# Splitting six of the second tile's expert-row gathers into a 120-row part and an 8-row part, with staged indices

A Trainium2 kernel in raw Bass, reviewed for correctness before it was run.

## The reference

~~~python
import math
import jax, jax.numpy as jnp
from jax import lax
import numpy as np
D_MODEL = 1024
BATCH = 1
SEQ = 256
DEPTH = 1
HEAD_DIM = 64
N_HEADS_MOBA = 8
N_HEADS_FOX = 8
MOBA_WIDTH = N_HEADS_MOBA * HEAD_DIM
FOX_WIDTH = N_HEADS_FOX * HEAD_DIM
MIX_WIDTH = MOBA_WIDTH + FOX_WIDTH
IN_WIDTH = 3 * MOBA_WIDTH + 3 * FOX_WIDTH + N_HEADS_FOX
MOBA_BLOCK = 256
MOBA_TOPK = 3
MOBA_QCHUNK = 64
FOX_QBLOCK = 128
N_BUCKETS = 32
MAX_DISTANCE = 128
N_MEM = 256
XATTN_HEADS = 4
XATTN_HEAD_DIM = D_MODEL // XATTN_HEADS
PEER_HEADS = 8
PEER_NKEYS = 128
PEER_N_EXPERTS = PEER_NKEYS * PEER_NKEYS
PEER_TOPK = 16
PEER_DKEY = 128
PEER_TOKEN_CHUNK = 128
EPS = 1e-6
NEG_INF = -1e30
kernel_name = "hymba_moba_fox_peer_layer"
def rmsnorm(x, g):
    xf = x.astype(jnp.float32)
    y = xf * lax.rsqrt(jnp.mean(xf * xf, axis=-1, keepdims=True) + EPS)
    return (y * g.astype(jnp.float32)).astype(x.dtype)
def t5_bucket(dist):
    max_exact = N_BUCKETS // 2
    d = jnp.maximum(dist, 0)
    df = jnp.maximum(d, 1).astype(jnp.float32)
    large = max_exact + (jnp.log(df / max_exact) / math.log(MAX_DISTANCE / max_exact)
                         * (N_BUCKETS - max_exact)).astype(jnp.int32)
    large = jnp.minimum(large, N_BUCKETS - 1)
    return jnp.where(d < max_exact, d, large)
def moba_attention(q, k, v, rel_bias):
    B, S, H, Dh = q.shape
    scale = Dh ** -0.5
    pad = (-S) % MOBA_BLOCK
    kp = jnp.pad(k, ((0, 0), (0, pad), (0, 0), (0, 0)))
    vp = jnp.pad(v, ((0, 0), (0, pad), (0, 0), (0, 0)))
    nblk = (S + pad) // MOBA_BLOCK
    kk = min(MOBA_TOPK, nblk)
    kh = kp.reshape(B, nblk, MOBA_BLOCK, H, Dh).transpose(0, 3, 1, 2, 4)
    vh = vp.reshape(B, nblk, MOBA_BLOCK, H, Dh).transpose(0, 3, 1, 2, 4)
    kmean = jnp.mean(kh.astype(jnp.float32), axis=3).astype(q.dtype)
    nq = S // MOBA_QCHUNK
    qc = q.reshape(B * nq, MOBA_QCHUNK, H, Dh)
    b_idx = jnp.repeat(jnp.arange(B, dtype=jnp.int32), nq)
    c_idx = jnp.tile(jnp.arange(nq, dtype=jnp.int32), B)
    head_ix = jnp.arange(H)
    offs = jnp.arange(MOBA_BLOCK, dtype=jnp.int32)
    blk = jnp.arange(nblk, dtype=jnp.int32)
    def one_chunk(args):
        qb, b, c = args
        kb, vb, km = kh[b], vh[b], kmean[b]
        t = c * MOBA_QCHUNK + jnp.arange(MOBA_QCHUNK, dtype=jnp.int32)
        i = (c * MOBA_QCHUNK) // MOBA_BLOCK
        bs = jnp.einsum('qhd,hnd->qhn', qb, km).astype(jnp.float32)
        bs = jnp.where(blk[None, None, :] < i, bs, NEG_INF)
        _, sel = lax.top_k(bs, kk)
        sel_valid = jnp.arange(kk)[None, None, :] < i
        ks = kb[head_ix[None, :, None], sel]
        vs = vb[head_ix[None, :, None], sel]
        s_sel = jnp.einsum('qhd,qhrld->qhrl', qb, ks).astype(jnp.float32) * scale
        kpos_sel = sel[..., None] * MOBA_BLOCK + offs
        bias_sel = rel_bias[t5_bucket(t[:, None, None, None] - kpos_sel),
                            head_ix[None, :, None, None]].astype(jnp.float32)
        s_sel = jnp.where(sel_valid[..., None], s_sel + bias_sel, NEG_INF)
        ko = lax.dynamic_index_in_dim(kb, i, axis=1, keepdims=False)
        vo = lax.dynamic_index_in_dim(vb, i, axis=1, keepdims=False)
        s_own = jnp.einsum('qhd,hld->qhl', qb, ko).astype(jnp.float32) * scale
        dist_own = t[:, None] - (i * MOBA_BLOCK + offs)[None, :]
        bias_own = rel_bias[t5_bucket(dist_own)].astype(jnp.float32).transpose(0, 2, 1)
        s_own = jnp.where((dist_own >= 0)[:, None, :], s_own + bias_own, NEG_INF)
        qn = qb.shape[0]
        logits = jnp.concatenate([s_sel.reshape(qn, H, kk * MOBA_BLOCK), s_own], axis=-1)
        p = jax.nn.softmax(logits, axis=-1).astype(v.dtype)
        p_sel = p[..., :kk * MOBA_BLOCK].reshape(qn, H, kk, MOBA_BLOCK)
        p_own = p[..., kk * MOBA_BLOCK:]
        return (jnp.einsum('qhrl,qhrld->qhd', p_sel, vs)
                + jnp.einsum('qhl,hld->qhd', p_own, vo))
    out = lax.map(one_chunk, (qc, b_idx, c_idx))
    return out.reshape(B, S, H, Dh)
def forgetting_attention(q, k, v, f_logit):
    B, S, H, Dh = q.shape
    scale = Dh ** -0.5
    c = jnp.cumsum(jax.nn.log_sigmoid(f_logit.astype(jnp.float32)), axis=1)
    cT = c.transpose(0, 2, 1)
    nqb = S // FOX_QBLOCK
    qb = q.reshape(B, nqb, FOX_QBLOCK, H, Dh).transpose(1, 0, 2, 3, 4)
    cb = c.reshape(B, nqb, FOX_QBLOCK, H).transpose(1, 0, 3, 2)
    kpos = jnp.arange(S, dtype=jnp.int32)
    def one_block(args):
        qq, cq, j = args
        s = jnp.einsum('bqhd,bkhd->bhqk', qq, k).astype(jnp.float32) * scale
        decay = cq[..., None] - cT[:, :, None, :]
        tpos = j * FOX_QBLOCK + jnp.arange(FOX_QBLOCK, dtype=jnp.int32)
        mask = kpos[None, :] <= tpos[:, None]
        s = jnp.where(mask, s + decay, NEG_INF)
        p = jax.nn.softmax(s, axis=-1).astype(v.dtype)
        return jnp.einsum('bhqk,bkhd->bqhd', p, v)
    out = lax.map(one_block, (qb, cb, jnp.arange(nqb, dtype=jnp.int32)))
    return out.transpose(1, 0, 2, 3, 4).reshape(B, S, H, Dh)
def hybrid_mixer(h, w_in, b_forget, rel_bias, g_moba_out, g_fox_out, w_out):
    B, S, _ = h.shape
    proj = h @ w_in
    cuts = np.cumsum([MOBA_WIDTH] * 3 + [FOX_WIDTH] * 3).tolist()
    qm, km, vm, qf, kf, vf, fl = jnp.split(proj, cuts, axis=-1)
    hd = lambda a, n: a.reshape(B, S, n, HEAD_DIM)
    o_a = moba_attention(hd(qm, N_HEADS_MOBA), hd(km, N_HEADS_MOBA), hd(vm, N_HEADS_MOBA), rel_bias)
    o_b = forgetting_attention(hd(qf, N_HEADS_FOX), hd(kf, N_HEADS_FOX), hd(vf, N_HEADS_FOX),
                               fl + b_forget)
    o = jnp.concatenate([rmsnorm(o_a.reshape(B, S, MOBA_WIDTH), g_moba_out),
                         rmsnorm(o_b.reshape(B, S, FOX_WIDTH), g_fox_out)], axis=-1)
    return o @ w_out
def memory_cross_attention(h, mem_n, w_q, w_k, w_v, w_o):
    B, S, _ = h.shape
    M = mem_n.shape[1]
    q = (h @ w_q).reshape(B, S, XATTN_HEADS, XATTN_HEAD_DIM)
    k = (mem_n @ w_k).reshape(B, M, XATTN_HEADS, XATTN_HEAD_DIM)
    v = (mem_n @ w_v).reshape(B, M, XATTN_HEADS, XATTN_HEAD_DIM)
    s = jnp.einsum('bshd,bmhd->bhsm', q, k).astype(jnp.float32) * XATTN_HEAD_DIM ** -0.5
    p = jax.nn.softmax(s, axis=-1).astype(v.dtype)
    o = jnp.einsum('bhsm,bmhd->bshd', p, v).reshape(B, S, D_MODEL)
    return o @ w_o
def peer_ffn(h, w_query, sub_keys_1, sub_keys_2, expert_down, expert_up):
    B, S, D = h.shape
    T = B * S
    hc = h.reshape(T // PEER_TOKEN_CHUNK, PEER_TOKEN_CHUNK, D)
    half = PEER_DKEY // 2
    def one_chunk(xc):
        C = xc.shape[0]
        qr = (xc @ w_query).reshape(C, PEER_HEADS, 2, half)
        s1 = jnp.einsum('chd,hnd->chn', qr[:, :, 0], sub_keys_1).astype(jnp.float32)
        s2 = jnp.einsum('chd,hnd->chn', qr[:, :, 1], sub_keys_2).astype(jnp.float32)
        v1, i1 = lax.top_k(s1, PEER_TOPK)
        v2, i2 = lax.top_k(s2, PEER_TOPK)
        cand = (v1[..., :, None] + v2[..., None, :]).reshape(C, PEER_HEADS, PEER_TOPK * PEER_TOPK)
        cand_idx = (i1[..., :, None] * PEER_NKEYS + i2[..., None, :]).reshape(
            C, PEER_HEADS, PEER_TOPK * PEER_TOPK)
        top_s, pos = lax.top_k(cand, PEER_TOPK)
        eidx = jnp.take_along_axis(cand_idx, pos, axis=-1)
        g = jax.nn.softmax(top_s, axis=-1)
        u = expert_down[eidx]
        a = jax.nn.gelu(jnp.einsum('cd,chkd->chk', xc, u).astype(jnp.float32), approximate=False)
        vv = expert_up[eidx]
        return jnp.einsum('chk,chkd->cd', (g * a).astype(vv.dtype), vv)
    return lax.map(one_chunk, hc).reshape(B, S, D)
def setup_inputs(seed: int = 0) -> dict:
    key = jax.random.key(seed)
    ks = jax.random.split(key, 24)
    nrm = lambda k, shape, s: jax.random.normal(k, shape, jnp.float32) * s
    gain = lambda k, shape: 1.0 + 0.01 * jax.random.normal(k, shape, jnp.float32)
    L = DEPTH
    return {
        "x": nrm(ks[0], (BATCH, SEQ, D_MODEL), 1.0),
        "mem": nrm(ks[1], (BATCH, N_MEM, D_MODEL), 1.0),
        "norm_mix": gain(ks[2], (L, D_MODEL)),
        "w_in": nrm(ks[3], (L, D_MODEL, IN_WIDTH), D_MODEL ** -0.5),
        "b_forget": 2.0 + 0.1 * jax.random.normal(ks[4], (L, N_HEADS_FOX), jnp.float32),
        "rel_bias": nrm(ks[5], (N_BUCKETS, N_HEADS_MOBA), 0.5),
        "g_moba_out": gain(ks[6], (L, MOBA_WIDTH)),
        "g_fox_out": gain(ks[7], (L, FOX_WIDTH)),
        "w_out": nrm(ks[8], (L, MIX_WIDTH, D_MODEL), MIX_WIDTH ** -0.5),
        "norm_xattn": gain(ks[9], (L, D_MODEL)),
        "norm_mem": gain(ks[10], (L, D_MODEL)),
        "w_xq": nrm(ks[11], (L, D_MODEL, D_MODEL), D_MODEL ** -0.5),
        "w_xk": nrm(ks[12], (L, D_MODEL, D_MODEL), D_MODEL ** -0.5),
        "w_xv": nrm(ks[13], (L, D_MODEL, D_MODEL), D_MODEL ** -0.5),
        "w_xo": nrm(ks[14], (L, D_MODEL, D_MODEL), D_MODEL ** -0.5),
        "norm_ffn": gain(ks[15], (L, D_MODEL)),
        "w_peer_query": nrm(ks[16], (L, D_MODEL, PEER_HEADS * PEER_DKEY), D_MODEL ** -0.5),
        "peer_subkeys_1": nrm(ks[17], (L, PEER_HEADS, PEER_NKEYS, PEER_DKEY // 2), (PEER_DKEY // 2) ** -0.5),
        "peer_subkeys_2": nrm(ks[18], (L, PEER_HEADS, PEER_NKEYS, PEER_DKEY // 2), (PEER_DKEY // 2) ** -0.5),
        "peer_expert_down": nrm(ks[19], (L, PEER_N_EXPERTS, D_MODEL), D_MODEL ** -0.5),
        "peer_expert_up": nrm(ks[20], (L, PEER_N_EXPERTS, D_MODEL), PEER_HEADS ** -0.5),
        "norm_final": gain(ks[21], (D_MODEL,)),
    }
def reference(x, mem, norm_mix, w_in, b_forget, rel_bias, g_moba_out, g_fox_out, w_out,
              norm_xattn, norm_mem, w_xq, w_xk, w_xv, w_xo, norm_ffn, w_peer_query,
              peer_subkeys_1, peer_subkeys_2, peer_expert_down, peer_expert_up, norm_final):
    for l in range(DEPTH):
        h = rmsnorm(x, norm_mix[l])
        x = x + hybrid_mixer(h, w_in[l], b_forget[l], rel_bias, g_moba_out[l], g_fox_out[l], w_out[l])
        h = rmsnorm(x, norm_xattn[l])
        mem_n = rmsnorm(mem, norm_mem[l])
        x = x + memory_cross_attention(h, mem_n, w_xq[l], w_xk[l], w_xv[l], w_xo[l])
        h = rmsnorm(x, norm_ffn[l])
        x = x + peer_ffn(h, w_peer_query[l], peer_subkeys_1[l], peer_subkeys_2[l],
                         peer_expert_down[l], peer_expert_up[l])
    return rmsnorm(x, norm_final)
_drawn_inputs = setup_inputs
def setup_inputs(seed=0):
    import zlib
    import numpy as np
    out = dict(_drawn_inputs(seed))
    spreads = {}
    factors = {'norm_mix': 3.129,
     'g_moba_out': 5.164,
     'g_fox_out': 5.415,
     'norm_xattn': 8.0,
     'norm_mem': 8.0,
     'norm_ffn': 35.944,
     'norm_final': 30.019}
    for name, (base, spread) in spreads.items():
        noise = np.random.default_rng([zlib.crc32(name.encode()), seed]).standard_normal(out[name].shape)
        drawn = base * np.exp(spread * noise) if base else spread * noise
        out[name] = __import__('jax').numpy.asarray(drawn.astype(out[name].dtype))
    for name, factor in factors.items():
        out[name] = (out[name] * factor).astype(out[name].dtype)
    return out
~~~

## The kernel before

This version passed the check below.

Parts that the change does not touch are left out, as marked.

~~~python
import math
from contextlib import ExitStack
import numpy as np
import concourse.bass as bass
from concourse import mybir
P = 128
D = 1024
SEQ = 256
T = SEQ // P
M = 256
KC = D // P
HD = 64
NH = 8
BLK = 512
XH_N, XHD = 4, 256
PH, PK = 8, 16
NKEY = 128
N_BUCKETS, MAX_DISTANCE = 32, 128
EPS = 1e-6
NEG = -1e30
W_SLOTS = 6
MEM_SLOT = 5
HC = BLK // 2
NS = 6
NB = 2
RINGS = ((0, 6), (48, 8), (80, 10), (100, 12))
RING = RINGS[-1][1]
SIDE_END = 148
LAG = 4
SPT = PH * PK
FDIST = 384
def bucket_rows():
    max_exact = N_BUCKETS // 2
    rows = np.zeros((N_BUCKETS + 1, FDIST), np.float32)
    for m in range(FDIST):
        d = (SEQ - 1) - m
        if d < 0:
            rows[N_BUCKETS, m] = NEG
            continue
        b = d
        if d >= max_exact:
            b = min(max_exact + int(math.log(d / max_exact) / math.log(MAX_DISTANCE / max_exact)
                                    * (N_BUCKETS - max_exact)), N_BUCKETS - 1)
        rows[b, m] = 1.0
    return rows
def hybrid_layer(nc, A, out, bias_scratch):
    f32, i32, u32, f32r = mybir.dt.float32, mybir.dt.int32, mybir.dt.uint32, mybir.dt.float32r
    ALU, ACT, AX = mybir.AluOpType, mybir.ActivationFunctionType, mybir.AxisListType
    expert_rows = A["expert_rows"]
    blocks = []
    for name, cols in (("w_in", 6), ("w_xk", 2), ("w_xv", 2), ("w_out", 2), ("w_xq", 2), ("w_xo", 2)):
        blocks += [(name, b) for b in range(cols)]
    SLOT = dict(zip(blocks, (0, 1, 2, 3, 4, 0, 1, 2, 3, 4, 0, 1, 2, 3, 4, MEM_SLOT)))
    NTH = {key: [k for k in blocks if SLOT[k] == SLOT[key]].index(key) + 1 for key in blocks}
    BEFORE = {key: [k for k in blocks if SLOT[k] == SLOT[key]][NTH[key] - 2] for key in blocks if NTH[key] > 1}
    halves = [(name, b, i) for name, b in blocks if name in ("w_xk", "w_xv", "w_in") for i in range(2)]
    HN = {key: q for q, key in enumerate(halves)}
# ... lines 58 to 64 left out
    def high(q):
        return [("high", q, 0)] if q < len(halves) else []
    def low(q):
        return [("low", q, 0)] if q < len(halves) else []
    def pair(name, t, p):
        return [(name, t, 2 * p), (name, t, 2 * p + 1)] if p < NH else []
    def whole_pair(t, p, between=()):
        return pair("PT", t, p) + pair("S", t, p + 1) + list(between) + pair("O", t, p)
    W_HALVES = 12
# ... lines 74 to 82 left out
    for q in range(W_HALVES):
        early, late = beside.get(q, ([], []))
        main += [half_job(q)] + (high(q + 2) + early + low(q + 2) + late if q < W_HALVES - 1 else [])
    fill = sum([quarters(*half_job(q)) for q in range(W_HALVES, len(halves) - 1)], [])
    main += pair("S", 0, 0) + high(W_HALVES + 1)
    late = low(W_HALVES + 1)
    for p in range(NH):
        now = fill[:4 - p % 2]
        fill = fill[len(now):]
        main += now[:2] + pair("PT", 0, p) + pair("S", 0, p + 1)
        for st in now[:2]:
# ... lines 94 to 105 left out
    wout, xq = [quarters("wout", 0, b) for b in range(2)], [quarters("xq", 0, b) for b in range(2)]
    last = quarters(*half_job(len(halves) - 1))
    main += wout[0][:2] + pair("S", 1, 0) + wout[1][:2] + [("o_scale", 0, 1), ("oT", 0, 1)]
    main += whole_pair(1, 0, wout[0][2:3]) + wout[0][3:] + whole_pair(1, 1, wout[1][2:3]) + wout[1][3:]
# ... lines 110 to 133 left out
              (111, ("sc", 1, 0)), (112, ("sc", 1, 1)), ((130, 132, 135, 137), ("wq", 1, 1)),
              (141, ("sc", 1, 2)), (142, ("sc", 1, 3))]
    HURRIED = (("wq_next", 0, 0), ("sc_next", 0, 0), ("sc_next", 0, 1), ("wq", 0, 0), ("sc", 0, 0), ("sc", 0, 1))
    OWN = ("root_x", "rstd_x", "xnorm", "square_p", "root_p", "rstd_p")
    def after_slot(n, products):
        own = []
        for i, (at, st) in enumerate(slots):
            if products and isinstance(at, tuple):
                own += [(i, st + (part,)) for part, when in enumerate(at) if when == n]
            elif products:
                own += [(i, st + (None,))] if at == n else []
            else:
                last = at[-1] if isinstance(at, tuple) else at
                own += [(i, st)] if (last if st[0] in OWN else last + (1 if st in HURRIED else LAG)) == n else []
        own.sort(key=lambda e: (e[1][0] in ("xPT",), e[0]))
        return [st for _, st in own]
    def buffer(n):
        since, size = [r for r in RINGS if r[0] <= n][-1]
        return (n - since) % size
    def users(n):
        return [m for m in range(n) if buffer(m) == buffer(n)]
    FREED_BY = {2: ("wout", 1, 1), 4: ("wout", 1, 0), 6: ("xq", 1, 1), 8: ("xO", 1, XH_N - 1), 10: ("xo", 1, 1)}
    def block_heads(name, t, b):
        if name.endswith("_first"):
            return range(1)
        if name.endswith("_next"):
            return range(1, 2)
        return range(2 if t == 0 and b == 0 else 4 * b, 4 * b + 4)
    TOP = ("keys", "key places", "keys out", "more keys", "more key places", "candidates", "sums", "sum places",
           "sums out", "more sums", "more sum places", "pairs", "ones", "picks", "experts", "gates")
    top_at = {}
    for H in range(1, T * PH):
        for j, part in enumerate(TOP):
            if H in (1, PH):
                n = (4 if H == 1 else SPT - 11) + j // 2
            elif H in (2, 4, PH + 1, PH + 2):
                n = {2: 13, 4: 41, PH + 1: SPT - 3, PH + 2: SPT + 9}[H] + 3 * j // 4
            else:
                n = (H - 1) * PK - (7 if H < 4 else 10) + j
            top_at.setdefault(n, []).append((part, H))
    def whole(steps, part):
        return [st[:3] for st in steps if len(st) == 3 or st[3] in (None, part)]
    ordered = whole(main + [st for n in range(SIDE_END) for st in after_slot(n, True)], 0)
    late_query = [("wq", 1, 1), ("sc", 1, 2), ("sc", 1, 3)]
# ... lines 178 to 184 left out
    MN = {key: n for n, key in enumerate(m_jobs)}
    VN = {key: n for n, key in enumerate(v_jobs)}
    AN = {key: n for n, key in enumerate(a_jobs)}
    ctx = ExitStack()
    with ctx:
        def sb(name, shape, dt=f32):
            return ctx.enter_context(nc.sbuf_tensor(name, shape, dt))
        def pb(name, shape, dt=f32):
            return ctx.enter_context(nc.psum_tensor(name, shape, dt))
        def sem(name):
            return ctx.enter_context(nc.semaphore(name))
        first = ExitStack()
        with first:
            W_r, SPARE_r, QKVB_r, XH_r, SG_r, diag_r = [
                first.enter_context(nc.sbuf_tensor(name + "_r", shape, f32r))
                for name, shape in (("weights", [P, W_SLOTS, KC * BLK]), ("spare", [P, 4, D]), ("qkvb", [P, 8, D]),
                                    ("x_and_h", [P, T, 2, D]), ("scaled_gffn", [P, 2, D]), ("diag", [P, NS, P]))]
        W = sb("weights", [P, W_SLOTS, KC * BLK])
        SPARE = sb("spare", [P, 4, D])
        QKVB = sb("qkvb", [P, 8, D])
        XH = sb("x_and_h", [P, T, 2, D])
        SG = sb("scaled_gffn", [P, 2, D])
        diag = sb("diag", [P, NS, P])
        Q = QKVB[:, 0:2, :].rearrange("p t (c x) -> p t c x", c=KC)
        K = QKVB[:, 2:4, :].rearrange("p t (c x) -> p t c x", c=KC)
        V = QKVB[:, 4:6, :]
        B = QKVB[:, 6:8, :].rearrange("p a (h x) -> p (a h) x", h=4)
        X = [XH[:, t, 0, :] for t in range(T)]
        HTpage = [XH[:, t, 1, :] for t in range(T)]
        HT = [h.rearrange("p (c x) -> p c x", c=KC) for h in HTpage]
        KM = sb("mem_k", [P, KC, M])
        VM = sb("mem_v", [P, 2, D])
        XS = SG[:, 0, :]
        XQ = XS[:, :].rearrange("p (c x) -> p c x", c=KC)
        gffn = SG[:, 1, :]
        ident = sb("ident", [P, P])
        FM = sb("fox_mask", [P, SEQ])
# ... lines 222 to 225 left out
        XPT = sb("x_probs_t", [P, 2, M])
# ... lines 227 to 239 left out
        rinv = sb("row_inv", [P, T, 2 * NH])
        guess_u, guess_i = sb("guess_u", [P, 1], u32), sb("guess_i", [P, 1], i32)
        guess, corr = sb("guess", [P, 1]), sb("corr", [P, 1])
        xsum = sb("x_sum", [P, 2])
        xinv = sb("x_inv", [P, 2])
        kv = sb("key_vals", [P, 2, PK])
        ku = sb("key_idx", [P, 2, PK], u32)
        kf = sb("key_idx_f", [P, 2, PK])
        tv = sb("top_vals", [P, PK])
        pos = sb("top_pos", [P, PK], u32)
        pab = sb("pos_ab", [P, 2, PK], u32)
        pabf = sb("pos_ab_f", [P, 2, PK])
        hot = sb("one_hot", [P, 2, PK, PK])
        iota16 = sb("iota16", [P, PK])
        picked = sb("picked", [P, 2, PK])
        tneg = sb("top_neg", [P, 1])
        texp = sb("top_exp", [P, PK])
        tsum = sb("top_sum", [P, 1])
        tinv = sb("top_inv", [P, 1])
        IDX = sb("expert_idx", [P, 3, PK], i32)
        GATE = sb("gates", [P, 3, PK])
        dots = sb("dots", [P, NS])
        gel = sb("gelu", [P, NS])
        wgt = sb("wgt", [P, NS])
        sums_r = diag_r.rearrange("p (a b) x -> p a (b x)", a=3)
        small, small_r = diag[0:NH, :, :].rearrange("p (a b) x -> p a (b x)", a=3), sums_r[0:NH, :, :]
        pick_r = sb("pick_rows", [P, NH], f32r)
        cand = Ssb[:, 0, :]
        sc = Ssb[:, 1, :].rearrange("p (a x) -> p a x", a=2)
        ROWS = [QKVB[:, 2 * i:2 * i + 2, :].rearrange("p a x -> p (a x)") for i in range(NB)]
        for b in (1, 0):
            ROWS += [W[:, SLOT[("w_out", b)], 2 * D * i:2 * D * (i + 1)] for i in range(2)]
        w_query = [of.rearrange("p a x -> p (a x)").rearrange("p (k c) -> p k c", k=KC)
                   for of in (SPARE[:, :, :], QKVB[:, 4:8, :])]
        def wslot(name, b):
            return SLOT[(name, b)]
        def wblk(name, b):
            return W[:, wslot(name, b), :].rearrange("p (k c) -> p k c", k=KC)
        SALL = [XH[:, 0, :, :].rearrange("p a x -> p (a x)"), W[:, wslot("w_xq", 1), 0:2 * D]]
        QR = [XS[:, :].rearrange("p (h x) -> p h x", h=PH),
              W[:, wslot("w_xq", 0), 0:D].rearrange("p (h x) -> p h x", h=PH)]
        gfin = W[:, wslot("w_xo", 0), 0:D]
        sk_nat = gffn[:, :].rearrange("p (h x) -> p h x", h=PH)
        brow = Pr[0:NH, :, :].rearrange("p a x -> p (a x)")[:, 0:FDIST]
        onehot = Ssb[0:N_BUCKETS + 1, :, :].rearrange("p a x -> p (a x)")[:, 0:FDIST]
        YS = X
# ... lines 286 to 301 left out
        YP = [y, v_pair]
        HP = [hp, a_pair]
# ... lines 304 to 311 left out
        w_first, first_high, first_low = sem("w_first"), sem("first_high"), sem("first_low")
        w_full = [sem(f"w_full{i}") for i in range(W_SLOTS)]
        id_ready, fm_ready, rel_one, io_ready = sem("id_ready"), sem("fm_ready"), sem("rel_one"), sem("io_ready")
        pool_ch, eps_ready = sem("pool_ch"), sem("eps_ready")
        sum_done = sem("sum_done")
        sq_done = sem("sq_done")
        xs_done = sem("xs_done")
        brow_out, ld_bias = sem("brow_out"), sem("ld_bias")
        sums_zero = sem("sums_zero")
        fz, fe, fe1, fl, nc_ready = sem("fz"), sem("fe"), sem("fe1"), sem("fl"), sem("nc_ready")
        high_ready, low_ready = sem("high_ready"), sem("low_ready")
        mh_ready, ml_ready, hh_ready, hl_ready = sem("mh_ready"), sem("ml_ready"), sem("hh_ready"), sem("hl_ready")
        p_ready, o_full = sem("p_ready"), sem("o_full")
        o_raw = sem("o_raw")
        xmax, xp = sem("xmax"), sem("xp")
        top_in, top_exp, idx_ready, gate_ready = sem("top_in"), sem("top_e"), sem("idx_ready"), sem("gate_ready")
        row_in = [sem(f"row_in{i}") for i in range(RING)]
        dot_done, gelu_done, diag_done, up_used = (sem("dot_done"), sem("gelu_done"), sem("diag_done"),
                                                   sem("up_used"))
        dve_ch = sem("dve_ch")
        w_done, hp_ready, top_ch = sem("w_done"), sem("hp_ready"), sem("top_ch")
        out_ready, out_done = sem("out_ready"), sem("out_done")
        def bank_of(key):
            if key in MN:
                return mb[MN[key] % 2]
            return vb[VN[key] % 2] if key in VN else ab[AN[key] % 2]
        def full(key):
            if key in MN:
                return m_full, MN[key] + 1
            return (v_full, VN[key] + 1) if key in VN else (a_full, AN[key] + 1)
        def freed(key):
            if key in MN:
                by_vector = key[0] == "wout"
                return (m_added if by_vector else m_free,
                        len([k for k in m_jobs[:MN[key] + 1] if (k[0] == "wout") == by_vector]))
            return (v_free, VN[key] + 1) if key in VN else (a_free, AN[key] + 1)
        roots = [st for st in ordered if st[0] in ("root_m", "root_h", "o_root", "root_x", "root_p")]
        roots += [("root_y", 0, 0), ("root_y", 1, 0)]
        BY_STEPS = [st for st in roots if st[1] == 1 and st[0] in ("root_x", "root_p")] + [("root_y", 0, 0)]
        SUMS = {key: n + 1 for n, key in enumerate(roots)}
        SQ = {key: n + 1 for n, key in enumerate(st for st in roots if st not in BY_STEPS)}
        scales = [st for st in whole(main, 3) + [st for _, st in slots]
                  if st[0] in ("scale_m", "scale_h", "o_scale")]
        XN = {key: n + 1 for n, key in enumerate(scales)}
        SN = {key[1:]: n for n, key in enumerate(st for st in main if st[0] == "S")}
        def col(name, t, i):
            return {"root_m": i, "root_h": 2 + t, "o_root": 4 + 2 * t + i, "root_x": 8 + 2 * t,
                    "root_p": 9 + 2 * t, "root_y": 12 + t}[name]
        ROWS += [W[:, wslot("w_xq", b), 2 * D:4 * D] for b in range(2)]
        ROWS += [KM[:, :, :].rearrange("p c x -> p (c x)"), VM[:, :, :].rearrange("p a x -> p (a x)")]
        ROWS += [W[:, wslot("w_xo", 1), 2 * D * i:2 * D * (i + 1)] for i in range(2)]
        def rms(name, t):
            return stat[:, col(name, t, 0):col(name, t, 0) + 1]
        MEM = [MEMS[:, 0, m, :] for m in range(2)]
        MEMT = [MEMS[:, 1, m, :].rearrange("p (c x) -> p c x", c=KC) for m in range(2)]
# ... lines 367 to 372 left out
        def _(sp):
# ... lines 374 to 377 left out
            def load_block(name, b):
                key = (name, b)
                if key in BEFORE:
                    sp.wait_ge(*used_up(*BEFORE[key]))
                src = A[name][0].rearrange("(k p) c -> p k c", p=P)[:, :, b * BLK:(b + 1) * BLK]
                sp.dma_start(W[:, SLOT[key], :].rearrange("p (k c) -> p k c", k=KC), src)\
                    .then_inc(w_full[SLOT[key]], 16)
            for t in range(T):
                sp.dma_start(X[t], A["x"][0, t * P:(t + 1) * P, :]).then_inc(ld_x[t], 16)
            load_gain(sp, 1)
            load_gain(sp, 2)
            for half, landed in enumerate((w_first, w_full[SLOT[("w_in", 0)]])):
                own = slice(half * HC, (half + 1) * HC)
                sp.dma_start(wblk("w_in", 0)[:, :, own], A["w_in"][0].rearrange("(k p) c -> p k c", p=P)[:, :, own])\
                    .then_inc(landed, 16)
            sp.wait_ge(rel_one, 1)
            sp.dma_start(relb[0:N_BUCKETS, :], A["rel_bias"]).then_inc(ld_rel, 16)
            sp.dma_start(onehot, A["bucket_rows"]).then_inc(ld_rel, 16)
            sp.dma_start(bf[:, :], A["b_forget"][0].rearrange("(h a) -> h a", a=1)).then_inc(ld_wf, 16)
            sp.dma_start(wf[:, :, :], A["w_in"][0].rearrange("(k p) c -> p k c", p=P)[:, :, 6 * BLK:6 * BLK + NH])\
                .then_inc(ld_wf, 16)
            load_block("w_in", 1)
            for m in range(2):
                sp.dma_start(MEM[m], A["mem"][0, m * P:(m + 1) * P, :]).then_inc(ld_mem[m], 16)
            for b in range(2, 5):
                load_block("w_in", b)
            load_block("w_in", 5)
            load_block("w_xk", 0)
            sp.wait_ge(brow_out, 16)
            for h in range(NH):
                toeplitz = bass.AP(tensor=bias_scratch.tensor, offset=h * P * FDIST + P - 1,
                                   ap=[[FDIST - 1, P], [1, SEQ]])
                sp.dma_start(B[:, h, :], toeplitz).then_inc(ld_bias, 16)
            for name, b in (("w_xk", 1), ("w_xv", 0), ("w_xv", 1)):
                load_block(name, b)
            sp.wait_ge(*full(("wina", 5, 1)))
            sp.wait_ge(*full(("winv", 5, 0)))
            for half, name in enumerate(("peer_subkeys_1", "peer_subkeys_2")):
                sp.dma_start(sk_nat[:, :, half * HD:(half + 1) * HD], A[name][0].rearrange("h n d -> n h d"))\
                    .then_inc(ld_sk, 16)
            load_block("w_out", 0)
            load_block("w_out", 1)
            sp.wait_ge(*full(("skT", 0, 1)))
            sp.dma_start(gffn[:, :], A["norm_ffn"][0:1, :].broadcast_to([P, D])).then_inc(ld_gffn, 16)
            load_block("w_xq", 0)
            load_block("w_xq", 1)
            sp.wait_ge(*full(("mV", 1, 1)))
            load_block("w_xo", 0)
            load_block("w_xo", 1)
            for b in range(2):
                if b == 1:
                    sp.wait_ge(o_full, 2 * T)
                sp.dma_start(w_query[b], A["w_peer_query"][0].rearrange("(k p) c -> p k c", p=P)
                             [:, :, b * BLK:(b + 1) * BLK]).then_inc(ld_query[b], 16)
            sp.wait_ge(v_full, VN[("xo", 1, 0)] + 1)
            sp.dma_start(gfin, A["norm_final"].rearrange("(a d) -> a d", a=1).broadcast_to([P, D]))\
                .then_inc(ld_gfin, 16)
            for t in range(T):
                sp.wait_ge(out_ready, t + 1)
                sp.dma_start(out[0, t * P:(t + 1) * P, :], YS[t]).then_inc(out_done, 16)
            sp.wait_ge(out_done, 16 * T)
        @block.gpsimd
        def _(pool):
            def link(ins, n):
                ins.then_inc(pool_ch, 1)
                pool.wait_ge(pool_ch, n)
            link(pool.memset(ident[:], 0.0), 1)
            pool.affine_select(out=ident[:], in_=ident[:], compare_op=ALU.not_equal, fill=1.0, base=0,
                               pattern=[[-1, P]], channel_multiplier=1).then_inc(id_ready, 1)
            pool.memset(relb[:], 1.0).then_inc(rel_one, 1)
            pool.memset(eps[:], EPS).then_inc(eps_ready, 1)
            link(pool.memset(FM[:], 0.0), 2)
            pool.affine_select(out=FM[:], in_=FM[:], compare_op=ALU.is_ge, fill=NEG, base=P,
                               pattern=[[-1, SEQ]], channel_multiplier=1).then_inc(fm_ready, 1)
            pool.memset(diag_r[:, :, :].bitcast(f32), 0.0).then_inc(sums_zero, 1)
            pool.iota(iota16[:], [[1, PK]], base=0, channel_multiplier=0,
                      allow_small_or_imprecise_dtypes=True).then_inc(io_ready, 1)
            for n in range(T * SPT):
                H, k = n // PK, n % PK
                if n == 0:
                    pool.wait_ge(idx_ready, 1)
                elif n == 8 or n > 8 and k == 0:
                    pool.wait_ge(idx_ready, H + 2)
                if users(n):
                    pool.wait_ge(up_used, users(n)[-1] + 1)
                elif buffer(n) in FREED_BY:
                    pool.wait_ge(*full(FREED_BY[buffer(n)]))
                pool.indirect_dma_start(ROWS[buffer(n)], None, expert_rows,
                                        bass.IndirectOffsetOnAxis(ap=IDX[:, H % 3, k:k + 1], axis=0))\
                    .then_inc(row_in[buffer(n)], 16)
        @block.scalar
        def _(act):
            for r in (4, 0, 3, 5):
                load_gain(act, r)
            act.wait_ge(eps_ready, 1)
            nc.scalar.activation(stat[:, 15:16], eps[:, 0:1], ACT.Sqrt)
            norm_n = [0]
            def square(key, src, junk):
                norm_n[0] += 1
                n = col(*key)
                nc.scalar.activation(junk, src, ACT.Square, scale=D ** -0.5 if key in BY_STEPS else 1.0,
                                     accum_out=stat[:, n:n + 1]).then_inc(sum_done, 1)
            def root(key, src, junk, width):
                square(key, src, junk)
                root_of_sum(key, width)
            def root_of_sum(key, width):
                n = col(*key)
                if key in BY_STEPS:
                    return
                act.wait_ge(sum_done, norm_n[0])
                nc.scalar.activation(stat[:, n:n + 1], stat[:, n:n + 1], ACT.Sqrt, bias=eps[:, 0:1],
# ... lines 489 to 618 left out
            def weight(n):
                i, H, k = n % NS, n // PK, n % PK
                act.wait_ge(dot_done, n + 1)
                nc.scalar.activation(gel[:, i:i + 1], dots[:, i:i + 1], ACT.Gelu, scale=rms("root_p", n // SPT)).then_inc(gelu_done, 1)
# ... lines 623 to 649 left out
        def _(dve):
# ... lines 651 to 686 left out
            def step(name, t, i):
# ... lines 688 to 695 left out
                elif name == "scale_m":
                    r = rstd(("root_m", 0, i))
                    nc.vector.tensor_scalar(MEM[i], MEM[i], r, None, ALU.mult).then_inc(xs_done, 1)
                elif name == "scale_h":
                    r = rstd(("root_h", t, 0))
                    nc.vector.tensor_scalar(V[:, t, :], X[t], r, None, ALU.mult).then_inc(xs_done, 1)
                elif name == "memT":
                    gained(key, i, MEMT[t], 24)
# ... lines 704 to 741 left out
                elif name == "fsum":
                    dve.wait_ge(fe, 1)
                    nc.vector.tensor_scalar(small[:, 2, :], small[:, 2, :], 1.0, None, ALU.add).then_inc(fe1, 1)
                    dve.wait_ge(fl, 1)
                    link(nc.vector.tensor_tensor(small[:, 0, :], small[:, 2, :], small[:, 1, :], ALU.subtract))
# ... lines 747 to 789 left out
                elif name == "o_scale":
                    r = rstd(("o_root", t, i))
                    part = HTpage[t][:, i * BLK:(i + 1) * BLK]
                    nc.vector.tensor_scalar(part, part, r, None, ALU.mult).then_inc(xs_done, 1)
                elif name == "oT":
                    gained(key, i, HT[t], 8)
# ... lines 796 to 805 left out
                elif name == "xS":
                    n = t * XH_N + i
                    src, m = job(key), xnmx[:, n % 2:n % 2 + 1]
                    link(nc.vector.tensor_reduce(m, src[:, 0:M], AX.X, ALU.max, negate=True))
                    nc.vector.tensor_scalar(m, m, rms("root_x", t), None, ALU.mult).then_inc(xmax, 1)
                elif name == "xnorm":
                    n = t * XH_N + i
                    dve.wait_ge(a_free, AN[("xS", t, i)] + 1)
                    link(nc.vector.reciprocal(xinv[:, n % 2:n % 2 + 1], xsum[:, n % 2:n % 2 + 1]))
                    nc.vector.tensor_scalar(XPr[:, n % 2, :], XPr[:, n % 2, :], xinv[:, n % 2:n % 2 + 1], None,
                                            ALU.mult).then_inc(xp, 1)
                elif name == "xO":
# ... lines 818 to 834 left out
            def first_head(side):
                blocks = cand[:, :].rearrange("p (i j a b) -> p i j a b", i=2, j=2, a=8)
                low, high = slice(0, 8), slice(8, PK)
                def experts(ks, nk, nb):
                    for s in range(2):
# ... lines 840 to 848 left out
                    after(t_mark(nc.vector.tensor_reduce(picked[:, :, ks], hot[:, :, ks, 0:nb], AX.X, ALU.add)))
                    nc.vector.scalar_tensor_tensor(out=IDX[:, 0, ks], in0=picked[:, 0, ks], scalar=float(NKEY),
                                                   in1=picked[:, 1, ks], op0=ALU.mult, op1=ALU.add)\
                        .then_inc(idx_ready, 1)
                for s in range(2):
                    m = t_mark(nc.vector.max(kv[:, s, low], side[s]))
# ... lines 855 to 861 left out
                after(t_mark(nc.vector.max_index(pos[:, low], tv[:, low], cand[:, 0:64])))
                t_mark(nc.vector.tensor_scalar(pab[:, 0, low], pos[:, low], 3, None, ALU.logical_shift_right))
                m = t_mark(nc.vector.tensor_scalar(pab[:, 1, low], pos[:, low], 7, None, ALU.bitwise_and))
                t_mark(nc.vector.tensor_copy(kf[:, :, low], ku[:, :, low]))
                after(m)
# ... lines 867 to 891 left out
                for r, (by, mask) in enumerate(((4, 8), (3, 8), (3, 7))):
                    t_mark(nc.vector.tensor_scalar(of_pos[:, r, :], pos[:, high], by, mask, ALU.logical_shift_right,
                                                   ALU.bitwise_and))
                m = t_mark(nc.vector.tensor_scalar(of_pos[:, 3, :], pos[:, high], 7, None, ALU.bitwise_and))
                t_mark(nc.vector.tensor_copy(kf[:, :, high], ku[:, :, high]))
                after(m)
                after(t_mark(nc.vector.tensor_copy(as_f, of_pos)))
                after(t_mark(nc.vector.tensor_tensor(pabf[:, :, high], as_f[:, 0:2, :], as_f[:, 2:4, :], ALU.add)))
                experts(high, 8, PK)
                dve.wait_ge(top_exp, 1)
                after(t_mark(nc.vector.reciprocal(tinv[:, :], tsum[:, :])))
                nc.vector.tensor_scalar(GATE[:, 0, :], texp[:, :], tinv[:, 0:1], None, ALU.mult)\
                    .then_inc(gate_ready, 1)
                dve.sem_clear(top_ch)
                top_n[0] = 0
            def top_part(part, H):
# ... lines 908 to 928 left out
                elif part == "candidates":
                    after(top_mark["key places"])
                    t_mark(nc.vector.tensor_copy(kf[:, :, :], ku[:, :, :]))
                    cv = cand[:, :].rearrange("p (a b) -> p a b", a=PK)
                    top_mark[part] = t_mark(nc.vector.tensor_tensor(
                        cv, kv[:, 0, :].unsqueeze(2).broadcast_to([P, PK, PK]),
                        kv[:, 1, :].unsqueeze(1).broadcast_to([P, PK, PK]), ALU.add))
                elif part in ("sums", "more sums"):
                    after(top_mark["sums out" if lo else "candidates"])
                    top_mark["sums"] = t_mark(nc.vector.max(tv[:, lo:lo + 8], cand[:, :]))
                elif part in ("sum places", "more sum places"):
                    after(top_mark["sums"])
                    top_mark["sum places"] = t_mark(nc.vector.max_index(pos[:, lo:lo + 8], tv[:, lo:lo + 8],
                                                                        cand[:, :]))
                    if lo:
                        nc.vector.tensor_scalar(tneg[:, 0:1], tv[:, 0:1], -1.0, rms("root_p", H // PH),
                                                ALU.mult, ALU.mult).then_inc(top_in, 1)
                elif part == "sums out":
                    after(top_mark["sum places"])
                    top_mark[part] = t_mark(nc.vector.match_replace(cand[:, :], tv[:, 0:8], cand[:, :], -3e38))
                elif part == "pairs":
                    after(top_mark["sum places"])
                    t_mark(nc.vector.tensor_scalar(pab[:, 0, :], pos[:, :], 4, None, ALU.logical_shift_right))
                    after(t_mark(nc.vector.tensor_scalar(pab[:, 1, :], pos[:, :], 15, None, ALU.bitwise_and)))
                    top_mark[part] = t_mark(nc.vector.tensor_copy(pabf[:, :, :], pab[:, :, :]))
                elif part == "ones":
                    after(top_mark["pairs"])
                    for s in range(2):
                        top_mark[part] = t_mark(nc.vector.tensor_tensor(
                            hot[:, s, :, :], pabf[:, s, :].unsqueeze(2).broadcast_to([P, PK, PK]),
                            iota16[:, :].unsqueeze(1).broadcast_to([P, PK, PK]), ALU.is_equal))
                elif part == "picks":
                    after(top_mark["ones"])
                    for s in range(2):
                        top_mark[part] = t_mark(nc.vector.tensor_tensor(
                            hot[:, s, :, :], hot[:, s, :, :],
                            kf[:, s, :].unsqueeze(1).broadcast_to([P, PK, PK]), ALU.mult))
                elif part == "experts":
                    after(top_mark["picks"])
                    after(t_mark(nc.vector.tensor_reduce(picked[:, :, :], hot[:, :, :, :], AX.X, ALU.add)))
                    nc.vector.scalar_tensor_tensor(out=IDX[:, H3, :], in0=picked[:, 0, :], scalar=float(NKEY),
                                                   in1=picked[:, 1, :], op0=ALU.mult, op1=ALU.add)\
                        .then_inc(idx_ready, 1)
                elif part == "gates":
                    dve.wait_ge(top_exp, H + 1)
                    after(t_mark(nc.vector.reciprocal(tinv[:, :], tsum[:, :])))
                    nc.vector.tensor_scalar(GATE[:, H3, :], texp[:, :], tinv[:, 0:1], None, ALU.mult)\
                        .then_inc(gate_ready, 1)
                    dve.sem_clear(top_ch)
            def static_scores(H):
                return SALL[H // PH][:, (H % PH) * 2 * NKEY:(H % PH + 1) * 2 * NKEY]
            def dot(n):
                i, rows = n % NS, ROWS[buffer(n)][:, 0:D]
                dve.wait_ge(row_in[buffer(n)], 16 * (len(users(n)) + 1))
                if n >= NS:
                    dve.wait_ge(gelu_done, n - NS + 1)
                nc.vector.tensor_tensor_reduce(out=rows, in0=HP[n // SPT][:, :], in1=rows,
                                               scale=1.0, scalar=0.0, op0=ALU.mult, op1=ALU.add,
                                               accum_out=dots[:, i:i + 1]).then_inc(dot_done, 1)
            def start_second():
                dve.wait_ge(a_free, len(a_jobs))
                nc.vector.tensor_tensor(HP[1][:, :], X[1], gffn[:, :], ALU.mult).then_inc(hp_ready, 1)
            def finish(t, rows):
                r = rstd(("root_y", t, 0))
                dve.wait_ge(ld_gfin, 16)
                nc.vector.scalar_tensor_tensor(out=YS[t], in0=rows, scalar=r, in1=gfin,
                                               op0=ALU.mult, op1=ALU.mult).then_inc(out_ready, 1)
            after_dots = ("wout", 1, 0)
            for st in whole(main, 3):
                if st != after_dots:
                    step(*st)
            scores_from = {1: ("sc_next", 0, 1), 2: ("sc", 0, 1), 4: ("sc", 0, 3), PH: ("sc", 1, 1), PH + 4: ("sc", 1, 3)}
            for n in range(T * SPT):
                if n == SPT:
                    start_second()
# ... lines 1004 to 1017 left out
            finish(1, YP[1][:, :])
        assert buffer(SIDE_END) == 0 and RING % NS == 0
        @block.tensor
        def _(pe):
# ... lines 1022 to 1030 left out
            def transposes(key, rows, half):
# ... lines 1032 to 1035 left out
                ins.then_inc(full(key)[0], 1)
            def product(bank, lo, n, lhs, rhs, chunks=KC, some=None):
                for k in some or range(chunks):
                    ins = nc.tensor.matmul(bank[:, lo:lo + n], lhs(k), rhs(k), start=(k == 0), stop=(k == chunks - 1))
# ... lines 1040 to 1055 left out
            def mem_low(k):
                return ML_r[:, :, k * P:(k + 1) * P]
            def half_product(bank, q, high, low, rows, part=None):
                w_low, w_high = half_block(q, W_r), WH_r[q % 2]
                if q and part in (None, 0):
                    pe.wait_ge(low_ready, q)
                some = range(KC) if part is None else range(4 * (part % 2), 4 * (part % 2) + 4)
                for c in range(2) if part is None else [part // 2]:
                    if rows:
                        ins = split_product(bank, c * HC, HC, lambda k: high(k)[:, c, :], lambda k: low(k)[:, c, :],
# ... lines 1066 to 1070 left out
            def quarter(part):
                return range(4) if part is None else range(part, part + 1)
            def step(name, t, i, part=None):
                key = (name, t, i)
                begins, ends = part in (None, 0), part in (None, 3)
                if name == "gains":
                    pe.wait_ge(id_ready, 1)
# ... lines 1078 to 1276 left out
            for n in range(SPT):
                flat_up(n)
                for st in after_slot(n, True):
                    step(*st)
            pe.wait_ge(v_free, len(v_jobs))
            for b in range(2):
                y_start(1, b)
# ... lines 1284 to 1292 left out
INPUTS = ["x", "mem", "norm_mix", "w_in", "b_forget", "rel_bias", "g_moba_out", "g_fox_out", "w_out", "norm_xattn",
          "norm_mem", "w_xq", "w_xk", "w_xv", "w_xo", "norm_ffn", "w_peer_query", "peer_subkeys_1",
          "peer_subkeys_2", "peer_expert_down", "peer_expert_up", "norm_final"]
def kernel(**inputs):
# ... lines 1297 to 1305 left out
    for key, a in arrays.items():
        aps[key[3:]] = nc.dram_tensor(key, a.shape, mybir.dt.from_np(a.dtype), kind="ExternalInput").ap()
    out = nc.dram_tensor("out", (1, SEQ, D), mybir.dt.float32, kind="ExternalOutput").ap()
    bias_scratch = nc.dram_tensor("bias_scratch", (NH, P, FDIST), mybir.dt.float32).ap()
# ... lines 1310 to 1313 left out
~~~

## The change

Six of the 256 expert-row gathers (`IN_TWO`) are issued as two indirect DMAs instead of one: partitions 0 to 119, then partitions 120 to 127. The last eight indices are first copied by the sync queue into a small tile, `few_idx`, so that the short gather reads its offsets from partition 0. A new semaphore, `ld_few`, tells the Pool queue when each index column has landed. `landed(n)` makes the dot product wait for both parts.

~~~diff
--- before.py
+++ after.py
@@ -26,8 +26,10 @@
 RINGS = ((0, 6), (48, 8), (80, 10), (100, 12))
 RING = RINGS[-1][1]
 SIDE_END = 148
 LAG = 4
+IN_TWO = (136, 160, 184, 208, 232, 248)
+MOST = 120
 SPT = PH * PK
 FDIST = 384
 def bucket_rows():
     max_exact = N_BUCKETS // 2
@@ -151,8 +153,10 @@
         since, size = [r for r in RINGS if r[0] <= n][-1]
         return (n - since) % size
     def users(n):
         return [m for m in range(n) if buffer(m) == buffer(n)]
+    def landed(n):
+        return 16 * sum(2 if m in IN_TWO else 1 for m in users(n) + [n])
     FREED_BY = {2: ("wout", 1, 1), 4: ("wout", 1, 0), 6: ("xq", 1, 1), 8: ("xO", 1, XH_N - 1), 10: ("xo", 1, 1)}
     def block_heads(name, t, b):
         if name.endswith("_first"):
             return range(1)
@@ -257,8 +261,9 @@
         tsum = sb("top_sum", [P, 1])
         tinv = sb("top_inv", [P, 1])
         IDX = sb("expert_idx", [P, 3, PK], i32)
         GATE = sb("gates", [P, 3, PK])
+        few_idx = sb("few_idx", [P - MOST, len(IN_TWO)], i32)
         dots = sb("dots", [P, NS])
         gel = sb("gelu", [P, NS])
         wgt = sb("wgt", [P, NS])
         sums_r = diag_r.rearrange("p (a b) x -> p a (b x)", a=3)
@@ -329,8 +334,9 @@
         dot_done, gelu_done, diag_done, up_used = (sem("dot_done"), sem("gelu_done"), sem("diag_done"),
                                                    sem("up_used"))
         dve_ch = sem("dve_ch")
         w_done, hp_ready, top_ch = sem("w_done"), sem("hp_ready"), sem("top_ch")
+        ld_few = sem("ld_few")
         out_ready, out_done = sem("out_ready"), sem("out_done")
         def bank_of(key):
             if key in MN:
                 return mb[MN[key] % 2]
@@ -431,9 +437,17 @@
                              [:, :, b * BLK:(b + 1) * BLK]).then_inc(ld_query[b], 16)
             sp.wait_ge(v_full, VN[("xo", 1, 0)] + 1)
             sp.dma_start(gfin, A["norm_final"].rearrange("(a d) -> a d", a=1).broadcast_to([P, D]))\
                 .then_inc(ld_gfin, 16)
+            def few(j):
+                H, k = IN_TWO[j] // PK, IN_TWO[j] % PK
+                sp.wait_ge(idx_ready, H + 2)
+                sp.dma_start(few_idx[:, j:j + 1], IDX[MOST:P, H % 3, k:k + 1]).then_inc(ld_few, 16)
+            few(0)
             for t in range(T):
+                if t == 1:
+                    for j in range(1, len(IN_TWO)):
+                        few(j)
                 sp.wait_ge(out_ready, t + 1)
                 sp.dma_start(out[0, t * P:(t + 1) * P, :], YS[t]).then_inc(out_done, 16)
             sp.wait_ge(out_done, 16 * T)
         @block.gpsimd
@@ -461,11 +475,21 @@
                 if users(n):
                     pool.wait_ge(up_used, users(n)[-1] + 1)
                 elif buffer(n) in FREED_BY:
                     pool.wait_ge(*full(FREED_BY[buffer(n)]))
-                pool.indirect_dma_start(ROWS[buffer(n)], None, expert_rows,
-                                        bass.IndirectOffsetOnAxis(ap=IDX[:, H % 3, k:k + 1], axis=0))\
-                    .then_inc(row_in[buffer(n)], 16)
+                if n in IN_TWO:
+                    j = IN_TWO.index(n)
+                    pool.indirect_dma_start(ROWS[buffer(n)][0:MOST, :], None, expert_rows,
+                                            bass.IndirectOffsetOnAxis(ap=IDX[0:MOST, H % 3, k:k + 1], axis=0))\
+                        .then_inc(row_in[buffer(n)], 16)
+                    pool.wait_ge(ld_few, 16 * (j + 1))
+                    pool.indirect_dma_start(ROWS[buffer(n)][MOST:P, :], None, expert_rows,
+                                            bass.IndirectOffsetOnAxis(ap=few_idx[:, j:j + 1], axis=0))\
+                        .then_inc(row_in[buffer(n)], 16)
+                else:
+                    pool.indirect_dma_start(ROWS[buffer(n)], None, expert_rows,
+                                            bass.IndirectOffsetOnAxis(ap=IDX[:, H % 3, k:k + 1], axis=0))\
+                        .then_inc(row_in[buffer(n)], 16)
         @block.scalar
         def _(act):
             for r in (4, 0, 3, 5):
                 load_gain(act, r)
@@ -978,9 +1002,9 @@
             def static_scores(H):
                 return SALL[H // PH][:, (H % PH) * 2 * NKEY:(H % PH + 1) * 2 * NKEY]
             def dot(n):
                 i, rows = n % NS, ROWS[buffer(n)][:, 0:D]
-                dve.wait_ge(row_in[buffer(n)], 16 * (len(users(n)) + 1))
+                dve.wait_ge(row_in[buffer(n)], landed(n))
                 if n >= NS:
                     dve.wait_ge(gelu_done, n - NS + 1)
                 nc.vector.tensor_tensor_reduce(out=rows, in0=HP[n // SPT][:, :], in1=rows,
                                                scale=1.0, scalar=0.0, op0=ALU.mult, op1=ALU.add,
~~~

## The check

The check is the build for the chip, then a run in the instruction-level simulator with its race detector on. The run must end, and the outputs must be finite and agree with the reference within bounds. The ways it can end:

A. it passes
B. a data race: two accesses to the same memory (SBUF, PSUM or DRAM) that nothing orders, a PSUM bank conflict among them
C. a semaphore race: a wait that different increments can meet, or an increment or clear that is not ordered with a wait and can change what the wait sees
D. deadlock or hang: instructions wait on each other for ever, whether the build finds the cycle, the simulator stops, or the run times out
E. NaN or inf turns up in an output or on the way
F. wrong values: finite, but they differ from the reference by more than the check allows
G. a read of memory that was never written or still holds another tile's data, or an access out of bounds
H. the build refuses the kernel: no space, an operand or instruction that the hardware rules do not allow, or a check of the builder such as low-precision accumulation
I. the chip stops the program with an error

## The review, before the run

**Row buffers and `row_in`.** Indices 136, 160, 184, 208 and 232 all use buffer 0, for example (232-100)%12 = 0; 248 uses buffer 4. Both parts add 16 to the same semaphore. `landed(n)` counts 32 for each split user and 16 for the others, so `dot` waits for the sum of everything issued on that buffer. At n = 244 the five earlier splits are counted. The next gather into a buffer waits on `up_used`, which follows the dot. The two parts write disjoint partitions. Safe.

**`IDX` reuse.** A slot is rewritten three heads later. Head 8's slot is rewritten by head 11, whose "experts" part falls at step 164, after dot 136. Head 10's is rewritten at 196, after dot 160, and head 11's at 212, after dot 184. Each dot waits for the short gather, which follows Pool's `ld_few` wait, so the sync read of `IDX` is covered. Heads 13, 14 and 15 are not overwritten.

**Index availability.** Head 0 increments `idx_ready` twice and each later head once, so `sp.wait_ge(idx_ready, H + 2)` is the right count.

**Deadlock.** `few(0)` precedes the wait for the first output, and `few(1)` follows it. DVE must therefore run `finish(0, …)` before dot 160. The call is in omitted lines, but tile 0's rows end at 127 and 32 steps remain. The `norm_final` load ahead of `few(0)` needs the "xo" product of tile 1. Buffer 10 is first used at n = 110 and waits on the next "xo" product, so that load clears early. Probably safe.

**Shapes and space.** `few_idx` is [8, 6] int32, 24 bytes per partition. Four-byte-per-partition loads already exist (`b_forget`). The offset APs have 120 and 8 rows, matching their destinations. Every `few_idx` column is written before use, and never twice. One more semaphore is unlikely to exhaust the supply.

**`ld_few`, the place that deserves the least trust.** Six sync DMAs add 16 each to one semaphore, and Pool uses partial counts: `pool.wait_ge(ld_few, 16 * (j + 1))`. This is sound only if copy j has completed before copy j+1 can be issued. The sync queue never waits on `ld_few`; its only gates here are `idx_ready` and `out_ready`. The Trainium skill's DMA page says that two in-flight DMAs sharing a semaphore can satisfy a count meant for the first, and that a shared queue does not order completions.

For an ordinary head, "experts" lands at step 16(H-1) + 4; head 10 is special, at 147. The order between copies therefore has to come through the previous split's dot:

- `few(0)` to `few(1)`: dot 136, then `idx_ready` 12 at step 147. Ordered.
- `few(1)` to `few(2)`: dot 160, then `idx_ready` 13 at 164. Ordered.
- `few(2)` to `few(3)`: dot 184, then `idx_ready` 15 at 196. Ordered.
- `few(3)` to `few(4)`: dot 208, then `idx_ready` 16 at 212. Ordered.
- `few(4)` to `few(5)`: dot 232, but `idx_ready` reaches 17 at 228. **Not ordered.**

The final spacing is 16 rather than 24, and it joins consecutive heads 14 and 15. DVE publishes head 15's indices before it has waited for gather 232. Nothing then prevents `few(5)` from being in flight with `few(4)`. Pool's wait for 80 at n = 232 starts from 64 and can be met by a mixture of both copies' increments. If so, the short gather could read column 4 of `few_idx` early. In simulated time the copies should be far apart, so the values would probably come out right, but a detector that works from ordering should object.

The existing kernel uses separate semaphores for several loads that are awaited separately (`ld_x[t]`, `ld_mem[m]`, `ld_query[b]`, `w_first` beside `w_full`). The remaining doubt is whether the detector treats same-queue DMA completions as ordered.

**Numerics.** The same rows reach the same partitions; nothing changes.

Chances: A 36%, B 5%, C 47%, D 5%, E 0.5%, F 1%, G 1.5%, H 3.5%, I 0.5%.

Forecast: C

## The result

The version failed with a semaphore race.

~~~text
SemaphoreRace: SP (I-124) increments semaphore 180:ld_few from 80 to 96 and is not ordered after Pool (I-1103)'s wait for it >= 80, which can be met by SP (I-122) (incremented it to 80) and also by this update: on hardware the wait may pass after either.
~~~

## The repair

A later version passed the same check. Against the failing version:

~~~diff
--- before.py
+++ after.py
@@ -329,19 +329,19 @@
         p_ready, o_full = sem("p_ready"), sem("o_full")
         o_raw = sem("o_raw")
         xmax, xp = sem("xmax"), sem("xp")
         top_in, top_exp, idx_ready, gate_ready = sem("top_in"), sem("top_e"), sem("idx_ready"), sem("gate_ready")
         row_in = [sem(f"row_in{i}") for i in range(RING)]
         dot_done, gelu_done, diag_done, up_used = (sem("dot_done"), sem("gelu_done"), sem("diag_done"),
                                                    sem("up_used"))
         dve_ch = sem("dve_ch")
         w_done, hp_ready, top_ch = sem("w_done"), sem("hp_ready"), sem("top_ch")
-        ld_few = sem("ld_few")
+        ld_few = [sem(f"ld_few{j}") for j in range(len(IN_TWO))]
         out_ready, out_done = sem("out_ready"), sem("out_done")
         def bank_of(key):
             if key in MN:
                 return mb[MN[key] % 2]
             return vb[VN[key] % 2] if key in VN else ab[AN[key] % 2]
         def full(key):
             if key in MN:
                 return m_full, MN[key] + 1
             return (v_full, VN[key] + 1) if key in VN else (a_full, AN[key] + 1)
@@ -435,19 +435,19 @@
                     sp.wait_ge(o_full, 2 * T)
                 sp.dma_start(w_query[b], A["w_peer_query"][0].rearrange("(k p) c -> p k c", p=P)
                              [:, :, b * BLK:(b + 1) * BLK]).then_inc(ld_query[b], 16)
             sp.wait_ge(v_full, VN[("xo", 1, 0)] + 1)
             sp.dma_start(gfin, A["norm_final"].rearrange("(a d) -> a d", a=1).broadcast_to([P, D]))\
                 .then_inc(ld_gfin, 16)
             def few(j):
                 H, k = IN_TWO[j] // PK, IN_TWO[j] % PK
                 sp.wait_ge(idx_ready, H + 2)
-                sp.dma_start(few_idx[:, j:j + 1], IDX[MOST:P, H % 3, k:k + 1]).then_inc(ld_few, 16)
+                sp.dma_start(few_idx[:, j:j + 1], IDX[MOST:P, H % 3, k:k + 1]).then_inc(ld_few[j], 16)
             few(0)
             for t in range(T):
                 if t == 1:
                     for j in range(1, len(IN_TWO)):
                         few(j)
                 sp.wait_ge(out_ready, t + 1)
                 sp.dma_start(out[0, t * P:(t + 1) * P, :], YS[t]).then_inc(out_done, 16)
             sp.wait_ge(out_done, 16 * T)
         @block.gpsimd
@@ -475,19 +475,19 @@
                 if users(n):
                     pool.wait_ge(up_used, users(n)[-1] + 1)
                 elif buffer(n) in FREED_BY:
                     pool.wait_ge(*full(FREED_BY[buffer(n)]))
                 if n in IN_TWO:
                     j = IN_TWO.index(n)
                     pool.indirect_dma_start(ROWS[buffer(n)][0:MOST, :], None, expert_rows,
                                             bass.IndirectOffsetOnAxis(ap=IDX[0:MOST, H % 3, k:k + 1], axis=0))\
                         .then_inc(row_in[buffer(n)], 16)
-                    pool.wait_ge(ld_few, 16 * (j + 1))
+                    pool.wait_ge(ld_few[j], 16)
                     pool.indirect_dma_start(ROWS[buffer(n)][MOST:P, :], None, expert_rows,
                                             bass.IndirectOffsetOnAxis(ap=few_idx[:, j:j + 1], axis=0))\
                         .then_inc(row_in[buffer(n)], 16)
                 else:
                     pool.indirect_dma_start(ROWS[buffer(n)], None, expert_rows,
                                             bass.IndirectOffsetOnAxis(ap=IDX[:, H % 3, k:k + 1], axis=0))\
                         .then_inc(row_in[buffer(n)], 16)
         @block.scalar
         def _(act):
~~~

## Why

The fault is one counting semaphore shared by six sync-queue copies and waited on at partial counts. `few(j)` issues `sp.dma_start(few_idx[:, j:j + 1], IDX[MOST:P, H % 3, k:k + 1]).then_inc(ld_few, 16)`. Pool then runs `pool.wait_ge(ld_few, 16 * (j + 1))`. The wait at 80 is the one with j = 4, at n = 232. The increment from 64 to 80 is `few(4)`, and the increment from 80 to 96 is `few(5)`.

Such a wait is clean only if the next copy cannot be issued until the wait has passed, or until the copies that it counts have completed. From `few(0)` to `few(5)`, the sync queue waits only on `idx_ready` and `out_ready`, which DVE increments, and never on Pool directly. Any order must run from Pool's wait to the short gather, to `dot`, to a later `idx_ready` increment by DVE, and so to the next copy.

For an ordinary head the "experts" part is entry 14 of `TOP`, so it falls at step (H-1)·16 - 10 + 14 = 16(H-1) + 4. Head 10 is special and falls at 147. Head 0 increments `idx_ready` twice, so head H brings it to H + 2, which is the count `few` waits for.

| Next copy | Needs head | Published at step | Previous split's dot |
|---|---|---|---|
| `few(1)` | 10 | 147 | 136 |
| `few(2)` | 11 | 164 | 160 |
| `few(3)` | 13 | 196 | 184 |
| `few(4)` | 14 | 212 | 208 |
| `few(5)` | 15 | 228 | 232 |

In the first four rows DVE publishes after the dot that needed the previous short gather, so the chain holds. In the last row the indices of head 15 are published four steps before dot 232. Nothing then places `few(5)` after Pool's wait for 80. The tool says exactly this: the update "from 80 to 96" "is not ordered after Pool (I-1103)'s wait for it >= 80".

`row_in` also takes two increments per split gather, but `landed(n)` waits only for the full sum issued so far. The next gather into that buffer waits on `up_used`, so no later increment can help to meet that wait.

The repair makes `ld_few` a list of six semaphores, signals `ld_few[j]` from copy j, and waits with `pool.wait_ge(ld_few[j], 16)`. Each semaphore now has one update and one wait, so `few(5)` cannot contribute to the wait for `few(4)`. This cures the fault rather than hiding it: the wait now counts precisely the copy whose bytes the short gather reads. The three changed lines belong together, and the diff changes nothing else. The split, the `IN_TWO` spacing, `landed` and the `idx_ready` waits are unchanged and passed in that later version.

The evidence does not settle whether the failing version would have produced right values. It also does not show whether making the sync queue wait for `ld_few` between copies would have satisfied the detector (not run).

## On a chip

It could do harm if the two copies overlapped. By the skill's page "DMA: Bandwidth & Descriptors", an 8-partition copy on this queue would use 8 engines and have its other 8 increments posted at once, so merely issuing `few(5)` could lift 72 to 80 before column 4 of `few_idx` had landed, and the short gather could then read offsets that had not been written yet. The two index publications are 16 DVE steps apart, so overlap looks unlikely; no chip run is shown.

## The review in hindsight

The review was right, and the step that decided it was the table of copies against dots: "`few(4)` to `few(5)`: dot 232, but `idx_ready` reaches 17 at 228. **Not ordered.**" It named the pair, the wait for 80 and the missing edge that the tool later reported. Its remaining doubt, whether completions on one queue count as ordered, is answered for this pair: sharing the SP queue did not spare it.

One point is loose rather than wrong. The stated condition, "sound only if copy j has completed before copy j+1 can be issued", is looser than what the table tested. The tool's message names the later increment's missing order after Pool's wait, and the table checked that stricter order through the dots. The review also stopped at "a mixture of both copies' increments" without working out that 8 + 8 early increments already make 16.

## What to carry to other kernels

When several DMAs signal one semaphore and a consumer waits at partial counts, check for every consecutive pair that the later DMA cannot be issued until the earlier wait has passed or the earlier DMA has completed. Check each pair with its own numbers: here four of the five pairs were ordered and only the last, with a spacing of 16 instead of 24, was not. Issue order on one queue supplies no such edge. One semaphore per in-flight transfer keeps another transfer from filling the count, as does waiting only for the full sum of everything that can have been issued; a semaphore that is used again still needs its next increment ordered after the earlier wait or after the increments that the wait counts.
